# A change to a kernel

A Trainium2 kernel in Tile. Each change is traced through the code before it is run; then its result is given, and at the end why.

## The inputs

From the reference program:

~~~python
D_MODEL = 1024
BATCH = 1
SEQ = 512
DEPTH = 1
DEC_BATCH = 8
DEC_SEQ = 1
PAST_LEN = 1024
PAGE_SIZE = 128
D_MIX = D_MODEL
D_A = D_MIX // 2
D_B = D_MIX - D_A
H_A = 4
DV_A = D_A // H_A
DK_A = DV_A // 2
GATE_RANK = 16
GATE_TEMP = 16.0
GLA_CHUNK = 64
H_B = 8
HD_B = D_B // H_B
DILATED_GROUPS = ((128, 1), (512, 4), (2048, 16))
WINDOW = 2048
ATTN_BLOCK = 128
N_BUCKETS = 32
MAX_EXACT = 16
MAX_DISTANCE = 2048
LN_EPS = 1e-5
RMS_EPS = 1e-6
DEEPNORM_ALPHA = (2.0 * DEPTH) ** 0.25
DEEPNORM_BETA = (8.0 * DEPTH) ** -0.25
SPLITS = (H_A * DK_A, H_A * DK_A, D_A, GATE_RANK, D_A, D_B, D_B, D_B, D_B)
D_IN = 256 + 256 + 512 + 16 + 512 + 512 + 512 + 512 + 512
kernel_name = "hymba_gla_dilated_swa_deepnorm_step"
F32 = jnp.float32
_drawn_inputs = setup_inputs
def setup_inputs(seed: int = 0) -> dict:
    key = jax.random.key(seed)
    ks = jax.random.split(key, 14)
    w_past = min(WINDOW, PAST_LEN)
    x_prompt = jax.random.normal(ks[0], (BATCH, SEQ, D_MODEL), F32)
    x_sample = jax.random.normal(ks[1], (DEC_BATCH, DEC_SEQ, D_MODEL), F32)
    state_gla = 0.5 * jax.random.normal(ks[2], (DEPTH, DEC_BATCH, H_A, DK_A, DV_A), F32)
    cache_k_win = jax.random.normal(ks[3], (DEPTH, DEC_BATCH, w_past, H_B, HD_B), F32)
    cache_v_win = jax.random.normal(ks[4], (DEPTH, DEC_BATCH, w_past, H_B, HD_B), F32)
    col_scale = np.ones((D_IN,), np.float32)
    offs = np.cumsum((0,) + SPLITS)
    col_scale[offs[2]:offs[3]] = DEEPNORM_BETA
    col_scale[offs[7]:offs[8]] = DEEPNORM_BETA
    w_in = jax.random.normal(ks[5], (DEPTH, D_MODEL, D_IN), F32) * (D_MODEL ** -0.5) * jnp.asarray(col_scale)
    w_alpha2 = jax.random.normal(ks[6], (DEPTH, GATE_RANK, H_A * DK_A), F32) * (GATE_RANK ** -0.5)
    b_alpha = 0.1 * jax.random.normal(ks[7], (DEPTH, H_A * DK_A), F32)
    gla_norm_g = 1.0 + 0.02 * jax.random.normal(ks[8], (DEPTH, DV_A), F32)
    w_out = jax.random.normal(ks[9], (DEPTH, D_MIX, D_MODEL), F32) * (D_MIX ** -0.5) * DEEPNORM_BETA
    ln_g = 1.0 + 0.02 * jax.random.normal(ks[10], (DEPTH, D_MODEL), F32)
    ln_b = 0.02 * jax.random.normal(ks[11], (DEPTH, D_MODEL), F32)
    rel_bias = 0.5 * jax.random.normal(ks[12], (N_BUCKETS, H_B), F32)
    return {"x_prompt": x_prompt, "x_sample": x_sample, "state_gla": state_gla,
            "cache_k_win": cache_k_win, "cache_v_win": cache_v_win,
            "w_in": w_in, "w_alpha2": w_alpha2, "b_alpha": b_alpha, "gla_norm_g": gla_norm_g,
            "w_out": w_out, "ln_g": ln_g, "ln_b": ln_b, "rel_bias": rel_bias}
def setup_inputs(seed=0):
    import zlib
    import numpy as np
    out = dict(_drawn_inputs(seed))
    spreads = {}
    factors = {'cache_k_win': 3.086, 'gla_norm_g': 8.0, 'ln_g': 2.857, 'ln_b': 2.83, 'rel_bias': 5.071}
    for name, (base, spread) in spreads.items():
        noise = np.random.default_rng([zlib.crc32(name.encode()), seed]).standard_normal(out[name].shape)
        drawn = base * np.exp(spread * noise) if base else spread * noise
        out[name] = __import__('jax').numpy.asarray(drawn.astype(out[name].dtype))
    for name, factor in factors.items():
        out[name] = (out[name] * factor).astype(out[name].dtype)
    return out
~~~

## The kernel

This version passes the check below. Parts that the changes do not touch are left out, as marked.

~~~python
import math
from collections import defaultdict
from contextlib import ExitStack
import numpy as np
import concourse.bass as bass
import concourse.tile as tile
from concourse import mybir
from concourse._compat import with_exitstack
F32 = mybir.dt.float32
F32R = mybir.dt.float32r
I32 = mybir.dt.int32
BF16 = mybir.dt.bfloat16
U8 = mybir.dt.uint8
# ... lines 14 to 16 left out
P = 128
DM = 1024
KT = DM // P
NP = 512
NB = 8
NT = NP + NB
TW = (NP // 2 + NB, NP // 2)
TS = (slice(0, TW[0]), slice(TW[0], NT))
TT = NP // P
Q0, QN = (0, P, TW[0], TW[0] + P), (P, P + NB, P, P)
HA, HB = 4, 8
GW = 256
# ... lines 29 to 35 stand in the diff
C_ID = 0
C_ONE = 128
C_BLK = 129
C_E2 = 131
C_PN = 259
# ... lines 41 to 46 stand in the diff
T_W = T_D + 258
N_WARM = 8
SLOTS = dict(
    g=27,
    w=6, r=2,
    sv=4,
    pt=4,
    t2=3, st=3,
# ... lines 55 to 63 left out
class Op:
    made = 0
    def __init__(self, eng, fn, args, kw):
        self.eng, self.fn, self.args, self.kw = eng, fn, args, kw
        Op.made += 1
        aps = [x for x in args if isinstance(x, bass.AP)]
        extra = [x for x in kw.values() if isinstance(x, bass.AP)]
        self.writes, self.reads = [aps[0]], aps[1:] + [x for k, x in kw.items() if isinstance(x, bass.AP) and k != "accum_out"]
        if "accum_out" in kw:
            self.writes.append(kw["accum_out"])
        if fn == "tensor_tensor_reduce":
            self.writes.append(self.reads.pop())
        n = max(size(x) for x in aps + extra)
        psum = any(x.tensor.space == bass.MemoryType.PSUM for x in aps)
        self.mode = None
# ... lines 79 to 119 left out
        self.name, self.eng, self.free = name, eng, 0.0
        self.port_from = self.port_to = self.last = 0.0
        self.mode, self.cells = None, {}
    def __getattr__(self, fn):
        return lambda *args, **kw: Op(self, fn, args, kw)
class Need:
    def __init__(self, tag, name, shape, dt=F32, spare=0):
        self.tags, self.name, self.shape, self.dt, self.spare = (tag,) if isinstance(tag, str) else tag, name, shape, dt, spare
class Pair:
    def __init__(self, *needs):
        self.needs = needs
class Batch(list):
    eng, mode, cells, port, gap = (property(lambda self, n=n: getattr(self[0], n)) for n in ("eng", "mode", "cells", "port", "gap"))
    cost = property(lambda self: sum(x.cost for x in self))
class At:
    def __init__(self, name, n=1):
        self.name, self.n = name, n
# ... lines 137 to 141 left out
class Plan:
    def __init__(self, nc):
        self.engines = {n: Engine(n, e) for n, e in (("PE", nc.tensor), ("DVE", nc.vector), ("ACT", nc.scalar),
                                                     ("POOL", nc.gpsimd), ("SP", nc.sync))}
# ... lines 146 to 151 left out
    def add(self, gen, prio):
        self.seq += 1
        self.tasks.append(Task(gen, prio, self.seq))
    def mark(self, name):
        self.marks[name] += 1
    def share(self, x, n):
        self.shares[x.tensor.name] = n
    def free(self, *xs):
        for x in xs:
            name = x.tensor.name
            self.shares[name] = self.shares.get(name, 1) - 1
            if self.shares[name] == 0:
                last = {}
                for (_, eng), end in self.uses.pop(name, {}).items():
                    last[eng] = max(last.get(eng, 0.0), end)
                tag, (pool, t, _) = self.slot_of.pop(name)
                self.slots[tag].append((pool, t, last))
# ... lines 169 to 191 left out
        for write, aps in ((False, op.reads), (True, op.writes)):
# ... lines 193 to 279 left out
        eng.free = max(eng.free, end)
# ... lines 281 to 287 left out
        for write, aps in ((False, op.reads), (True, op.writes)):
# ... lines 289 to 293 left out
def trunk(ctx: ExitStack, tc: tile.TileContext, xT, xp, xs, state, ck, cv, w_in, wab, gnorm,
          w_out, ln_g, ln_b, rel_bias, c_f, c_m, c_t,
          y_p, y_s, st_p, st_s, kw_p, vw_p, kw_s, vw_s):
    nc = tc.nc
    PS = bass.MemoryType.PSUM
    Op.made = 0
    plan = Plan(nc)
    T, V, S, G, D = (plan.engines[n] for n in ("PE", "DVE", "ACT", "POOL", "SP"))
# ... lines 302 to 305 left out
    for tag, n in SLOTS.items():
        plan.pool(tag, n, buf)
    for tag, n in BANKS.items():
        plan.pool(tag, n, acc)
    mark, free, add = plan.mark, plan.free, plan.add
    def bank(tag, name):
        return Need(tag, name, [P, 512])
    def cst(name, shape, dt=F32):
        return const.tile(shape, dt, name=name)
    def rsqrt(o, x, scale, eps, between=None):
        t = yield Need("m", "newton", [P, size(x)])
        t = t[:x.ap[0][1]]
        yield V.tensor_scalar(x, x, scale, eps, op0=ALU.mult, op1=ALU.add)
        yield S.activation(o, x, AF.Ln)
        yield S.activation(o, o, AF.Exp, scale=-0.5)
        if between:
            add(between, 5)
            yield S.activation(t, o, AF.Square)
            yield S.mul(t, t, x)
            yield S.activation(t, t, AF.Copy, scale=-0.5, bias=1.5)
            yield S.mul(o, o, t)
        else:
            yield V.tensor_tensor(t, o, o, op=ALU.mult)
            yield V.tensor_tensor(t, t, x, op=ALU.mult)
            yield V.tensor_scalar(x, o, -0.5, None, op0=ALU.mult)
            yield V.scalar_tensor_tensor(o, t, -3.0, x, op0=ALU.add, op1=ALU.mult)
        free(t)
    def copy(o, x):
        return V.tensor_copy(o, x), S.copy(o, x)
    def split(raw, hi, lo):
        yield S.copy(hi, raw)
        yield V.tensor_tensor(lo, raw, hi.bitcast(F32), op=ALU.subtract)
# ... lines 338 to 353 stand in the diff
    vnt, vat = cst("vnt", [P, 4, NB]), cst("vat", [P, 4, NB])
    lt = cst("lt", [P, 2, 64])
    o_pv, o_bs, o_as = cst("o_pv", [P, 4, NB]), vnt, cst("o_as", [P, NB * HA])
    yts = lt[:, 0, :].rearrange("p (m b) -> p m b", b=NB)
    ga_s, gb_s = cst("ga_s", [P, 4, NB]), cst("gb_s", [P, 4, NB])
    tabr = dram.tile([HB, T_R, T_P], F32, name="tabr")
    vad = dram.tile([NB, 512], F32, name="vad")
    qsd = dram.tile([NB, 512], F32, name="qsd")
    psd_s = dram.tile([64, 256], F32, name="psd_s")
    B = {}
    def make(key, need, n=1):
        B[key] = yield need
        if n > 1:
            plan.share(B[key], n)
        mark(key)
    class Group:
# ... lines 370 to 377 left out
        def load(self, i):
# ... lines 379 to 381 left out
            yield D.dma_start(raw, rows.rearrange("(k p) n -> p k n", p=P))
            raws.append((self, i, raw))
            mark("raw")
        def part(self, name):
            tags = ("w",)
            if self.src is w_out:
                tags += ("sv",) * (plan.marks["sample"] == 2) + ("pt",) * (plan.marks["ob1"] == HB) + ("g",)
            return (yield Need(tags, name + self.name, [P, self.kk, self.w], F32R, spare=tags[-1] == "g"))
        def split(self, i, raw):
            a = yield from self.part(f"hi{i}_")
            b = yield from self.part(f"lo{i}_")
            self.tiles.append((a, b))
# ... lines 394 to 405 left out
    names = [("ka", 2, P), ("qa", 2, P), ("qb", 4, P), ("kb", 4, P), ("vb", 2, GW), ("gb", 4, P), ("va", 2, GW), ("ga", 4, P)]
# ... lines 407 to 415 left out
        for j in range(n):
            yield At("raw", j + 1)
            g, i, raw = raws[j]
            yield from g.split(i, raw)
    xh, xl, xraw, xt = [], [], [], []
    zw = plan.alloc(Need("t1", "zw", [P, KT, 32]))
    wz = plan.alloc(Need("t1", "wz", [P, 256]))
# ... lines 423 to 428 stand in the diff
    FIRST = (("x", 0, TS[0]), ("w", 0, 1), ("x", 0, TS[1]), ("w", 1, 2), ("x", 1), ("w", 2, 4), ("x", 2), ("x", 3),
             ("w", 4, 6), ("x", 4), ("x", 5), ("w", 6, 8), ("x", 6), ("x", 7))
    ka_raw = []
    def first_loads():
        za = w_in[:, OFF["za"]:OFF["za"] + 16].rearrange("(k p) n -> p k n", p=P)
        for n, a, *b in FIRST:
            if n == "x":
                c = b[0] if b else slice(0, NT)
                if a % 2 == 0 and c.start == 0:
                    xraw.append((yield Need("g", f"x_raw{a}", [P, 2, NT])))
                yield D.dma_start(xraw[a // 2][:, a % 2, c], xT[a * P:(a + 1) * P, c])
            else:
                if a % 4 == 0:
                    ka_raw.append((yield Need("r", f"raw_ka{a}", [P, 4, GW])))
                rows = w_in[a * P:b[0] * P, OFF["ka"]:OFF["ka"] + GW]
                yield D.dma_start(ka_raw[a // 4][:, a % 4:a % 4 + b[0] - a, :], rows.rearrange("(k p) n -> p k n", p=P))
            mark("first")
        yield D.dma_start(zw[:, :, :16], za)
        mark("zw")
        yield D.dma_start(cf, c_f[:, :C_E2])
        add(weight_loads(), 3)
        B["rb_raw"] = yield Need("t1", "rb_raw", [64, NB, HB])
        for i in range(2):
            yield D.dma_start(B["rb_raw"][i * 32:i * 32 + 32], rel_bias[:, None, :].to_broadcast([32, NB, HB]))
        yield D.dma_start(cm_w, c_m)
        mark("const")
        yield D.dma_start(gn, gnorm)
    ka_hl = []
    def first_splits():
        for j, (n, a, *b) in enumerate(FIRST):
            yield At("first", j + 1)
            if n == "x":
                c = b[0] if b else slice(0, NT)
                if a % 2 == 0 and c.start == 0:
                    for l in (xh, xl):
                        y = yield Need("g", f"xx{a}", [P, 2, NT], F32R)
                        xt.append(y)
# ... lines 466 to 468 left out
            else:
                if a % 4 == 0:
                    hl = []
                    for x in ("hi", "lo"):
                        hl.append((yield Need("w", f"{x}_ka{a}", [P, 4, GW], F32R)))
                    ka_hl.append(hl)
# ... lines 475 to 478 left out
                r = slice(a % 4, a % 4 + b[0] - a)
# ... lines 480 to 537 left out
        ps = yield bank("t", "ps_rows")
# ... lines 539 to 556 left out
    def dense():
# ... lines 558 to 587 left out
        for x in ("qh0", "ql0", "qh1", "ql1"):
            yield from make(x, Need("g", x, [P, 4, 256], F32R), 4)
        for i in range(4):
            yield from feature(groups[f"qb{i}"], parts("q", q_s, i, 0.125))
        for i in range(4):
            yield from make(f"kp{i}", Need("g", f"kp{i}", [P, 2, 512], F32R), 2)
            yield from feature(groups[f"kb{i}"], parts("k", k_s, i, 1.0))
        for i in range(2):
            for u in range(2):
                yield from make(f"vhl{i}{u}", Need("g", f"vhl{i}{u}", [P, 2, 4, 2, 64], F32R))
            yield from token(groups[f"vb{i}"], *vb_into(i))
        yield from gates("gb", gb_s)
        for u in range(2):
            yield from make(f"va{u}", Need("g", f"va{u}", [P, 2, 512]))
        for i in range(2):
            yield from token(groups[f"va{i}"], *va_into(i))
        yield from gates("ga", ga_s)
        free(*xt)
        for t in range(TT):
# ... lines 607 to 612 left out
        for t, c, w in ((2, 0, 512), (2, 512, 512), (3, 0, 512), (3, 512, GW), (3, 768, GW)):
            yield from out_unit(t, c, w)
    def gate_decay(pz):
        zT = yield Need("t1", "zT", [P, QN[1]])
        yield At("const")
        yield V.tensor_reduce(one16, ident.rearrange("p (j r) -> p j r", r=32)[:, :, 16], axis=AX.X, op=ALU.add)
# ... lines 619 to 621 left out
        la = yield Need("g", "la", [P, 2 * NP + 2 * NB])
        b = yield Need("g", "b", [P, 2 * NP])
        B["b"] = b
        plan.share(b, 3)
        zp = yield Pair(*(bank(("s", "t"), f"ps_z{j}") for j in range(TT)))
        yield Batch(T.matmul(zp[j][:, m * QN[1]:m * QN[1] + QN[j]], wz[j * 32:j * 32 + 32, m * P:m * P + P], zT[j * 32:j * 32 + 32, :QN[j]],
                             start=m == 0, stop=m == 1, skip_group_check=True) for m in range(2) for j in range(TT))
        free(zT, wz)
        zv = [x[:, :2 * QN[1]].rearrange("p (m t) -> p m t", m=2) for x in zp]
        lv, bv = (x[:, :2 * NP].rearrange("p (m t) -> p m t", m=2) for x in (la, b))
        ls = la[:, 2 * NP:].rearrange("p (m b) -> p m b", m=2)
        parts_ = [(zv[j][:, :, :P], lv[:, :, j * P:j * P + P], lv[:, :, j * P:j * P + P]) for j in range(TT)]
        parts_.append((zv[1][:, :, P:], ls, la_s))
        for j in (0, 1, 4, 2, 3):
            z, o, to = parts_[j]
            yield S.activation(o, z, AF.Abs)
            yield S.activation(o, o, AF.Exp, scale=-1.0)
            yield S.activation(o, o, AF.Ln, bias=1.0)
            yield V.scalar_tensor_tensor(to, z, 0.0, o, op0=ALU.min, op1=ALU.subtract)
            if j == 4:
                mark("la_s")
                continue
# ... lines 644 to 650 stand in the diff
        yield At("const")
        tab = dram.tile([HB, T_P], F32, name="tab")
        raw = yield Need("g", "ct_raw", [66, T_D])
        yield D.dma_start(raw, c_t[:, :T_D])
        ct = yield Need("g", "ct", [66, T_D], F32R)
        yield V.tensor_copy(ct, raw)
        free(raw)
        tsb = yield Need("g", "tsb", [HB, T_P])
        yield V.memset(tsb[:, T_D:], NEG)
        yield At("rb")
        pt = yield bank("t", "ps_tab")
        yield T.matmul(pt[:HB, :T_D], rb[:, 0, :], ct, start=True, stop=True)
        yield copy(tsb[:, :T_D], pt[:HB, :T_D])
        free(pt)
        yield D.dma_start(tab, tsb)
        free(ct, tsb)
        yield D.dma_start(tabr, tab[:, None, :].to_broadcast([HB, T_R, T_P]))
        mark("tab")
    def gla_levels():
        yield At("b")
        for n in ("ks0", "ks1", "near"):
            yield At("zero_" + n)
        b, qa, ka = B["b"], B["qa"], B["ka"]
        B["qs"] = yield Need("g", "qs", [P, 2, 2, NP // 2])
        made = []
        for li, h in enumerate(LEVELS):
            W = NP // (2 * h)
            bv = b.rearrange("p (w x) -> p w x", x=2 * h)
            d = yield Need("g", f"d{h}", [P, 2 * NP])
            yield V.tensor_tensor(d.rearrange("p (w x) -> p w x", x=2 * h), bv,
                                  bv[:, :, h - 1:h].to_broadcast([P, 2 * W, 2 * h]), op=ALU.subtract)
            dv = d.rearrange("p (m w u h) -> p m w u h", m=2, u=2, h=h)
            yield S.activation(dv[:, :, :, 1, :], dv[:, :, :, 1, :], AF.Exp, scale=1.0 / 16)
            if h > 1:
                yield S.activation(dv[:, :, :, 0, :], dv[:, :, :, 0, :], AF.Exp, scale=-1.0 / 16)
            yield At("ka_done", 4)
            yield At("qa_done", 4)
            yield At("level", li // 2)
            qv = qa.rearrange("p m (w u h) -> p m w u h", u=2, h=h)
            kv = ka.rearrange("p m (w u h) -> p m w u h", u=2, h=h)
            qs, ks = B["qs"][:, li % 2], B[f"ks{li % 2}"]
            yield V.tensor_tensor(qs.rearrange("p m (w h) -> p m w h", h=h), qv[:, :, :, 1, :], dv[:, :, :, 1, :], op=ALU.mult)
            if h > 1:
                yield V.tensor_tensor(ks.rearrange("p m (w u h) -> p m w u h", u=2, h=h)[:, :, :, 0, :],
# ... lines 695 to 739 stand in the diff
        yield At("ka_done", 4)
        yield At("qa_done", 4)
        yield At("const")
        qk = yield Need("g", "qk", [P, 2, NP])
        yield V.tensor_tensor(qk, B["qa"], B["ka"], op=ALU.mult)
        free(B["ka"])
        for cc in range(2):
            ps = yield bank("t", "ps_dg")
            for i in range(4):
                c, m = cc * 2 + i // 2, i % 2
                yield T.transpose(ps[:, i * P:i * P + P], qk[:, m, c * P:c * P + P], ident)
            yield V.tensor_reduce(dg[:, cc * 8:cc * 8 + 8], ps.rearrange("p (i d) -> p i d", d=64), axis=AX.X, op=ALU.add)
            free(ps)
        free(qk)
        mark("dg")
    def gla_state():
        yield At("b")
# ... lines 757 to 769 stand in the diff
            ps = yield bank("t", "ps_kt")
            for c in range(TT):
                yield T.transpose(ps[:, c * P:c * P + P], kd[:, m, c * P:c * P + P], ident)
            yield copy(kt[:, m].rearrange("p c t -> p (c t)"), ps)
# ... lines 774 to 853 stand in the diff
            if n == "q":
                h, l = (B[f"q{x}{u}"][:, m, :] for x in "hl")
            else:
                h, l = (B[f"kp{m}"][:, x, u * 256:u * 256 + 256] for x in range(2))
            yield S.mul(h, ps[:, :256], scale)
            yield V.scalar_tensor_tensor(l, ps[:, :256], scale, h.bitcast(F32), op0=ALU.mult, op1=ALU.subtract)
            if u == 0:
                yield S.mul(own[:, m, :], ps[:, 256:TW[0]], scale)
# ... lines 862 to 868 left out
    def keys_out(ps, m, u):
        if m % 2 + u == 0:
            yield from make(f"kw{m // 2}", Need("g", f"kw{m // 2}", [P, 2, NP]))
# ... lines 872 to 875 left out
    def keys_store():
        yield At("kw", 8)
        yield At("y0_done", 1)
        for i in range(2):
            kw = B[f"kw{i}"].rearrange("p m (b j) -> p m b j", j=32)
            for m in range(2):
                for a in range(4):
                    c = (2 * i + m) * P + a * 32
                    yield D.dma_start(kw_p[:, c:c + 32].rearrange("(b i) j -> i b j", i=32), kw[a * 32:a * 32 + 32, m])
            free(B[f"kw{i}"])
    def sample_v(x, n, out):
# ... lines 887 to 889 left out
        yield D.dma_start(out, rows)
        free(rows)
        mark(n + "_out")
    def va_into(i):
        def evac_f(ps, f):
            c = slice(i * GW + f * P, i * GW + f * P + P)
            yield copy(vat[:, 2 * i + f, :], ps[:, GW:TW[0]])
# ... lines 897 to 899 left out
            yield copy(B["va0"][:, :, c], ps[:, :GW].rearrange("p (t c) -> p t c", t=2))
            mark("va_done")
            free(ps)
        def evac(ps, t):
            yield copy(B["va1"][:, t - 2, i * GW:i * GW + GW], ps)
# ... lines 905 to 945 left out
    def scores(m, pi, qt):
# ... lines 947 to 958 left out
        every = [(v, q) for v in range(2) for q in (qt if own else qt[:1])]
        pr = yield Pair(*(Need("pr", f"pr{2 * m + v}{q}", [P, (q + 1) * P if own else n]) for v, q in every))
        ps = yield Pair(*(bank(("s", "d"), f"ps_s{2 * m + v}{q}") for v, q in every))
        pr, ps = ({(v, q): z[every.index((v, q if own else qt[0]))] for v in range(2) for q in qt} for z in (pr, ps))
# ... lines 963 to 974 left out
        ps, pr = ps_all[:, cols], pr_all[:, cols]
# ... lines 976 to 980 left out
        mx, sums = ms[:, 0:1], ms[:, 1:2]
        yield V.tensor_tensor_reduce(pr, ps, strip[:, w - n:], -1.0, 3.0e38, ALU.add, ALU.min, mx)
        free(ps_all, strip)
        yield S.activation(pr, pr, AF.Exp, bias=mx, scale=-1.0, accum_out=sums)
        yield V.reciprocal(sums, sums)
        yield V.tensor_scalar(pr, pr, sums, None, op0=ALU.mult), S.mul(pr, pr, sums)
# ... lines 987 to 1009 left out
    def weighted(h, pi):
# ... lines 1011 to 1020 left out
        pv = yield bank(("s", "t"), f"ps_pv{h}{pi}")
# ... lines 1022 to 1066 left out
        yield V.tensor_tensor(prod, q_rows, k_rows, op=ALU.mult)
# ... lines 1068 to 1080 left out
        ps = yield bank("t", "ps_sl")
# ... lines 1082 to 1088 left out
        yield V.tensor_reduce(mx_s, sl_, axis=AX.X, op=ALU.max, negate=True)
        p_s = yield Need("t2", "p_s", [64, 257])
        yield S.activation(p_s, sl_, AF.Exp, bias=mx_s, accum_out=sum_s)
        free(ps)
        yield V.reciprocal(sum_s, sum_s)
        yield V.tensor_scalar(p_s, p_s, sum_s, None, op0=ALU.mult)
# ... lines 1095 to 1105 left out
        yield V.tensor_tensor(o_bs, o_bs, o_pv, op=ALU.add)
# ... lines 1107 to 1129 left out
    def sample_gla():
# ... lines 1131 to 1133 left out
        yield S.activation(a_s, la_s, AF.Exp, scale=1.0 / 16)
# ... lines 1135 to 1141 left out
        for i in range(2):
# ... lines 1143 to 1159 left out
            s4s.append(s4)
        og = yield bank(("s", "t"), "ps_og")
        yield Batch(T.matmul(og[j % 4 * 32:j % 4 * 32 + 32, :P], qx[:, j * 32:j * 32 + 32], s4s[j // 8][:, j // 2 % 4, j % 2, :],
                             start=j < 4, stop=j >= 12, skip_group_check=True) for j in range(16))
        free(qx, *s4s)
        o_r = yield Need("t1", "o_r", [P, P])
        yield copy(o_r, og[:, :P])
        free(og)
        sq = yield Need("t1", "sq_r", [P, P])
        ss, rs = cst("ss_s", [P, 1]), cst("rs_s", [P, 1])
        yield S.activation(sq, o_r, AF.Square, accum_out=ss)
        free(sq)
        yield from rsqrt(rs, ss, 1.0 / P, RMS_EPS)
        yield V.tensor_scalar(o_r, o_r, rs, None, op0=ALU.mult)
        ps = yield bank("t", "ps_ort")
        yield T.transpose(ps[:, :P], o_r, ident)
        free(o_r)
        for d in range(2):
            yield copy(o_as.rearrange("p (c d m u) -> p c d m u", d=2, m=2, u=2)[:, :, d],
# ... lines 1179 to 1182 left out
    def gate_into(n, own, m):
        def evac(ps, u):
# ... lines 1185 to 1187 left out
            yield S.activation(sg, ps[:, :n_u], AF.Exp, scale=-1.0)
            yield S.activation(sg, sg, AF.Ln, bias=1.0)
            yield S.activation(sg, sg, AF.Exp, scale=-1.0)
            yield V.tensor_tensor(B[f"{n}{u}"][:, m, :], ps[:, :256], sg[:, :256], op=ALU.mult)
            mark(f"{n}{u}{m}")
            mark(f"{n}{u}_done")
            if u == 0:
                yield V.tensor_tensor(own[:, m, :], ps[:, 256:n_u], sg[:, 256:], op=ALU.mult)
# ... lines 1196 to 1198 left out
    def mix_tiles(n, u):
        if n == "a":
            yield At(f"ga{u}_done", 4)
# ... lines 1202 to 1205 left out
        for x in "hl":
            yield from make(f"m{x}{n}{u}", Need("g", f"m{x}{n}{u}", [P, 4, TW[u]], F32R))
    def mix_a(u, j):
        yield At(f"oa_done{2 * u + j}")
        yield At(f"mla{u}")
        yield At(f"ga{u}_done", 4)
        ga, oa = B[f"ga{u}"], B[f"oa{u}"]
        tl = slice(j * P, j * P + P)
# ... lines 1214 to 1221 stand in the diff
        mark(f"mix_a{u}")
        if plan.marks[f"mix_a{u}"] == 2:
            free(ga)
    def mix_b(u, m):
        yield At(f"ob{u}{m}", 2)
        yield At(f"gb{u}{m}")
        yield At(f"mlb{u}")
        gb = B[f"gb{u}"][:, m, :]
        yield V.tensor_tensor(gb, gb, B[f"obT{u}{m}"], op=ALU.mult)
        free(B[f"obT{u}{m}"])
        yield from split(gb, B[f"mhb{u}"][:, m, :GW], B[f"mlb{u}"][:, m, :GW])
        mark(f"mix_b{u}{m}")
        mark(f"mix_b{u}")
        if plan.marks[f"mix_b{u}"] == 4:
            free(B[f"gb{u}"])
    def mix_sample_a():
# ... lines 1238 to 1241 left out
        yield V.scalar_tensor_tensor(gas, o_as.rearrange("p (b h) -> p b h", h=HA), gn, gas, op0=ALU.mult, op1=ALU.mult)
        yield from split(ga_s, B["mha0"][:, :, GW:], B["mla0"][:, :, GW:])
        mark("mix_sa")
    def mix_sample_b():
# ... lines 1246 to 1248 left out
        yield V.tensor_tensor(gb_s, gb_s, o_bs, op=ALU.mult)
        yield from split(gb_s, B["mhb0"][:, :, GW:], B["mlb0"][:, :, GW:])
        mark("mix_sb")
    def ln_rows():
        yield At("y0_done", 1)
        for n, src in (("gamma", ln_g), ("beta", ln_b)):
            B[n] = yield Need("g", n, [P, DM])
            yield D.dma_start(B[n], src.to_broadcast([P, DM]))
            mark("ln")
    def residual(t):
# ... lines 1259 to 1264 left out
        B["stats", t] = cst(f"stats{t}", [P, 4, 6])
        yield D.dma_start(y, xp[t * P:t * P + P, :])
        mark(f"y{t}")
    def out_unit(t, c, w):
        u, tl, cs = t // 2, slice((t % 2) * P, (t % 2) * P + P), slice(c % 512, c % 512 + w)
        g = wo[c // 512]
        ps = yield bank("d", f"ps_y{t}{c // GW}")
        for k in range(KT):
            yield g.at(k)
            yield At(f"mix_b{u}{k}") if k < 4 else At(f"mix_a{u}", t % 2 + 1)
            mh, ml = (B[f"m{x}{'ba'[k // 4]}{u}"][:, k % 4, tl] for x in "hl")
# ... lines 1276 to 1279 left out
        ps = []
# ... lines 1281 to 1313 left out
    def out_evac(t, g, ps):
        yield At(f"y{t}")
        y, st = B["y", t], B["stats", t]
# ... lines 1317 to 1324 left out
    def residual_sample():
# ... lines 1326 to 1334 left out
        ps = yield bank("t", "ps_ys")
# ... lines 1336 to 1338 left out
        sums, rstd = cst("sums_s", [64, 2]), cst("rstd_s", [64, 1])
        yield V.tensor_reduce(sums[:, 0:1], y, axis=AX.X, op=ALU.add)
        ps = yield bank("t", "ps_ms")
# ... lines 1342 to 1345 left out
        sq = yield Need("t1", "sq_s", [64, P])
        yield S.activation(sq, y, AF.Square, accum_out=sums[:, 1:2])
        free(sq)
        ps = yield bank("t", "ps_vs")
# ... lines 1350 to 1353 left out
        yield V.scalar_tensor_tensor(y, y, rstd, gamma, op0=ALU.mult, op1=ALU.mult)
        yield V.tensor_tensor(y, y, beta, op=ALU.add)
        yield D.dma_start(by_tile(y_s, KT), y)
        free(w)
    def norm(t):
        y, st = B["y", t], B["stats", t]
# ... lines 1360 to 1376 left out
    warm = plan.alloc(Need("t1", "warm", [P, 512], BF16))
    nc.vector.memset(warm, 0.0)
    warm_ps = plan.alloc(bank("t", "warm_ps"))
# ... lines 1380 to 1412 left out
    with tc.manual_schedule():
        plan.run()
    assert plan.issued == Op.made, (plan.issued, Op.made)
def bucket(dist):
    d = np.maximum(dist.astype(np.float32), np.float32(1.0))
    lg = np.float32(16) + np.log(d / np.float32(16)) / np.float32(math.log(128.0)) * np.float32(16)
    return np.where(dist < 16, dist, np.minimum(lg.astype(np.int32), 31))
def count(dist):
    c = (dist <= 128).astype(int) + ((dist % 4 == 0) & (dist <= 512)) + ((dist % 16 == 0) & (dist <= 2048))
    return np.where(dist < 0, 0, c)
def constants():
    f = np.zeros((P, C_W), np.float32)
    p = np.arange(P)
    f[:, C_ID:C_ID + P] = np.eye(P)
    f[:, C_ONE] = 1.0
    f[:, C_BLK:C_BLK + 2] = (p[:, None] // 64) == np.arange(2)[None]
    r = np.arange(64)
    f[:64, C_E2:C_E2 + P] = (r[:, None] % 2) == (p[None] // 64)
    col = np.arange(32)
# ... lines 1432 to 1439 stand in the diff
    keys = np.concatenate([128 - k, np.where(k < 96, 512 - 4 * k, 1024 - 16 * (k - 96)), [0, 0]])
    dist = np.concatenate([511 - np.arange(T_D), keys])
    t = np.zeros((66, T_W), np.float32)
    c = count(dist)
    t[bucket(np.maximum(dist, 0)), np.arange(T_W)] = 1.0
    t[32:64] = t[0:32]
# ... lines 1446 to 1452 stand in the diff
def kernel(x_prompt, x_sample, state_gla, cache_k_win, cache_v_win, w_in, w_alpha2, b_alpha, gla_norm_g,
           w_out, ln_g, ln_b, rel_bias):
    import concourse.bacc as _bacc
    import concourse.tile as _tile
    from concourse import mybir as _mybir
    from concourse.bass_utils import run_bass_kernel_spmd as _run
    A = np.asarray
    xp, xs = A(x_prompt).reshape(512, 1024), A(x_sample).reshape(8, 1024)
    wa2, ba = A(w_alpha2).reshape(16, 256), A(b_alpha).reshape(1, 256)
    f, m, t = constants()
    def keys(c):
        c = A(c).reshape(8, 1024, 512)
        c = np.concatenate([c[:, 896:], c[:, 512:896:4], c[:, 0:512:16]], axis=1)
        return c.reshape(8, 2, 128, 512).transpose(0, 2, 1, 3)
    def values(c):
        c = keys(c).transpose(0, 2, 1, 3).reshape(8, 256, 4, 128)
        return c.transpose(0, 3, 2, 1).reshape(8, 128, 2, 512)
    ins = {
        "xT": np.concatenate([xp[:256], xs, xp[256:]], axis=0).T, "xp": xp, "xs": xs,
        "state": A(state_gla).reshape(2048, 128), "ck": keys(cache_k_win), "cv": values(cache_v_win),
        "w_in": A(w_in).reshape(1024, D_IN), "wab": np.concatenate([wa2] * 6 + [ba] * 2, axis=0),
        "gnorm": A(gla_norm_g).reshape(128, 1), "w_out": A(w_out).reshape(1024, 1024),
        "ln_g": A(ln_g).reshape(1, 1024), "ln_b": A(ln_b).reshape(1, 1024), "rel_bias": A(rel_bias).reshape(32, 8),
# ... lines 1476 to 1479 left out
    for name, a in ins.items():
        a = np.ascontiguousarray(a)
        arrays[f"in_{name}_dram"] = a
        args.append(nc.dram_tensor(f"in_{name}_dram", a.shape, _mybir.dt.from_np(a.dtype), kind="ExternalInput").ap())
    for i, (shape, _) in enumerate(_OUTS):
        args.append(nc.dram_tensor(f"out_{i}_dram", shape, F32, kind="ExternalOutput").ap())
# ... lines 1486 to 1488 left out
    return tuple(r.results[0][f"out_{i}_dram"].reshape(s) for i, (_, s) in enumerate(_OUTS))
~~~

## The check

Each version is built for the chip and then run in the instruction-level simulator with its race detector on. The run must end, and the outputs must be finite and agree with the reference within bounds. A version can fail by a data race, a semaphore race, a deadlock, NaN or inf, wrong values, a read of memory that it has not written, or a refusal by the build. The simulator fills memory that was never written with NaN and refuses most reads of bytes that still belong to an earlier tile. Tile gives a tile its slot at its first write; tiles of one tag take their slots in the order in which the code first writes them, while other ready work may be reordered; a deadlock over slots is found when the kernel is built. The race detector takes semaphore waits and drains, with what follows from them, as order. Queue order serves between TensorE's matmuls and transposes, except in the row-tile case below; on another engine it does not order a compute instruction's write after an earlier compute instruction's read, whatever the distance. It also counts as data races, when nothing orders them, two engines on one PSUM bank and 32-partition quadrant, reads included; two matmuls from different row tiles of one tiling mode into one bank and quadrant; and two Pool instructions in which different Q7 cores both read or both write the same 16 partitions, the cores being counted from each operand's start partition. A wait on an engine's compute instruction covers its earlier compute instructions. Most reads of SBUF or PSUM bytes last written under another tensor's name are refused, padding included.

## Change 1, to the kernel above

~~~diff
--- before.py
+++ after.py
@@ -29,7 +29,9 @@
 ALPHA = 2.0 ** 0.25
 LN_EPS = 1e-5
 RMS_EPS = 1e-6
-LEVELS = (32, 16, 8, 4, 2, 1, 64)
+LEVELS = (32, 16, 8, 4, 2, 1)
+CH = 64
+NC = NP // CH
 NEG = -1.0e30
 OFF = dict(qa=0, ka=256, va=512, za=1024, ga=1040, qb=1552, kb=2064, vb=2576, gb=3088)
 D_IN = 3600
@@ -41,6 +43,7 @@
 C_LN = 291
 C_AV = 355
 C_W = 419
+C_M = len(LEVELS) * 32 + CH
 T_P = 640
 T_R = 23
 T_D = 512
@@ -338,16 +341,17 @@
     cf = cst("cf", [P, C_E2])
     ident = cf[:, C_ID:C_ID + P]
     one = cf[:, C_ONE:C_ONE + 1]
-    ones = one.to_broadcast([P, P])
     blk = cf[:, C_BLK:C_BLK + 2]
-    cm_w = cst("cm", [P, (len(LEVELS) - 1) * 8], I32)
-    cm = cm_w.bitcast(U8).rearrange("p (l t) -> p l t", t=32)
+    cm_w = cst("cm", [P, C_M // 4], I32)
+    cm = cm_w.bitcast(U8)[:, :len(LEVELS) * 32].rearrange("p (l t) -> p l t", t=32)
+    cm_d = cm_w.bitcast(U8)[:, len(LEVELS) * 32:]
     gn = cst("gn", [P, 1])
+    keep = cst("keep", [P, P])
     rb = cst("rb", [66, NB, HB], F32R)
     ka_s, qa_s = cst("ka_s", [P, 2, NB]), cst("qa_s", [P, 2, NB])
     la_s = cst("la_s", [P, 2, NB])
     dg = cst("dg", [P, TT * HA])
-    el = cst("el", [P, 2, TT])
+    el = cst("el", [P, 2, NC])
     ssq, rmss = cst("ssq", [P, TT * HA]), cst("rmss", [P, TT * HA])
     q_s, k_s = cst("q_s", [P, 4, NB]), cst("k_s", [P, 4, NB])
     q_rows = cst("q_rows", [32, P])
@@ -423,6 +427,8 @@
     one16 = cst("one16", [P, 1])
     def clear():
         yield V.memset(wz, 0.0)
+        yield V.memset(keep, 1.0)
+        yield V.memset(keep[:, CH:CH + 1], 0.0)
         yield G.memset(zw, 0.0)
         for j in range(4):
             yield S.dma_start(wz[j * 32:j * 32 + 18], wab[80:98])
@@ -644,7 +650,7 @@
             if j != 1:
                 free(zp[j])
             for m in range(2):
-                yield V.tensor_tensor_scan(bv[:, m, j * P:j * P + P], ones, lv[:, m, j * P:j * P + P], 0.0, ALU.mult, ALU.add)
+                yield V.tensor_tensor_scan(bv[:, m, j * P:j * P + P], keep, lv[:, m, j * P:j * P + P], 0.0, ALU.mult, ALU.add)
         free(zp[1], la)
         mark("b")
     def bias_table():
@@ -695,45 +701,34 @@
                                       kv[:, :, :, 0, :], dv[:, :, :, 0, :], op=ALU.mult)
             free(d)
             made.append((li, h, ks if h > 1 else ka, qs))
-            if li % 2 or h == 64:
+            if li % 2:
                 add(gla_level(made), 22)
                 made = []
         free(b)
-        for h2 in range(2):
-            x = yield Need("g", f"att{h2}", [P, 8, P])
-            yield G.memset(x[64:, :, :64], 0.0)
-            B[f"att{h2}"] = x
-        mark("att_new")
-        yield At("level", (len(LEVELS) + 1) // 2)
+        yield At("level", len(LEVELS) // 2)
         free(*(B[n] for n in ("ks0", "ks1", "qs", "ka")))
         mark("levels_out")
         yield At("level_done", 2 * len(LEVELS))
-        for r in (0, 64):
-            for h2 in range(2):
-                yield copy(B[f"att{h2}"][r:r + 64, :, r:r + 64], B["near"][r:r + 64, h2])
-        free(B["near"])
+        yield At("dg")
+        for h2 in range(2):
+            yield V.copy_predicated(B["near"][:, h2], cm_d[:, None, :].to_broadcast([P, 8, CH]),
+                                    dg.rearrange("p (c u) -> p c u", u=2)[:, :, h2:h2 + 1].to_broadcast([P, 8, CH]))
         mark("att")
     def gla_level(made):
-        h = made[0][1]
-        w = max(h, 32)
-        ps = yield Pair(*(bank("s", f"ps_l{h}{h2}") for h2 in range(2)))
+        w = 32
+        ps = yield Pair(*(bank("s", f"ps_l{made[0][1]}{h2}") for h2 in range(2)))
         yield Batch(T.matmul(ps[h2][j * 64:j * 64 + 64, (i * 8 + c * 2 + m) * w:(i * 8 + c * 2 + m) * w + w],
                              ks[h2 * 64:h2 * 64 + 64, m, c * P + j * 64:c * P + j * 64 + 64],
                              qs[h2 * 64:h2 * 64 + 64, m, c * 64 + j * w:c * 64 + j * w + w], start=True, stop=True)
                     for i, (_, _, ks, qs) in enumerate(made)
-                    for c in range(TT) for m in range(2) for j in range(64 // w) for h2 in range(2))
+                    for c in range(TT) for m in range(2) for j in range(2) for h2 in range(2))
         mark("level")
-        if h == 64:
-            yield At("att_new")
         for h2 in range(2):
             for i, (li, h, _, _) in enumerate(made):
                 x = ps[h2][:, i * 8 * w:(i + 1) * 8 * w].rearrange("p (c w) -> p c w", w=w)
-                if h == 64:
-                    yield copy(B[f"att{h2}"][:64, :, 64:], x[:64])
-                else:
-                    o = B["near"][:, h2].rearrange("p c (w u h) -> p c w u h", u=2, h=h)[:, :, :, 1, :]
-                    mk = cm[:, li, :].rearrange("p (w h) -> p w h", h=h)[:, None].to_broadcast([P, 8, 32 // h, h])
-                    yield V.copy_predicated(o, mk, x.rearrange("p c (w h) -> p c w h", h=h))
+                o = B["near"][:, h2].rearrange("p c (w u h) -> p c w u h", u=2, h=h)[:, :, :, 1, :]
+                mk = cm[:, li, :].rearrange("p (w h) -> p w h", h=h)[:, None].to_broadcast([P, 8, 32 // h, h])
+                yield V.copy_predicated(o, mk, x.rearrange("p c (w h) -> p c w h", h=h))
                 mark("level_done")
             free(ps[h2])
     def gla_diagonal():
@@ -757,13 +752,13 @@
         yield At("ka_done", 4)
         yield At("qb", 8)
         b, ka = B["b"], B["ka"]
-        bw = b.rearrange("p (c t) -> p c t", t=P)
+        bw = b.rearrange("p (c t) -> p c t", t=CH)
         kd = yield Need("g", "kd", [P, 2, NP])
-        kdw = kd.rearrange("p m (c t) -> p (m c) t", t=P)
-        yield V.tensor_tensor(kdw, bw[:, :, P - 1:P].to_broadcast([P, 2 * TT, P]), bw, op=ALU.subtract)
+        kdw = kd.rearrange("p m (c t) -> p (m c) t", t=CH)
+        yield V.tensor_tensor(kdw, bw[:, :, CH - 1:CH].to_broadcast([P, 2 * NC, CH]), bw, op=ALU.subtract)
         yield S.activation(kd, kd, AF.Exp, scale=1.0 / 16)
         yield V.tensor_tensor(kd, kd, ka, op=ALU.mult)
-        yield S.activation(el.rearrange("p m c -> p (m c)"), bw[:, :, P - 1], AF.Exp, scale=1.0 / 16)
+        yield S.activation(el.rearrange("p m c -> p (m c)"), bw[:, :, CH - 1], AF.Exp, scale=1.0 / 16)
         free(b, ka)
         kt = yield Need("g", "kt", [P, 2, TT, P])
         for m in range(2):
@@ -774,80 +769,85 @@
             free(ps)
         free(kd)
         yield At("va_done", 2 * TT)
-        st = B["st"] = yield Need("g", "st_all", [P, TT, 2, P])
-        plan.share(st, 3)
-        kv = yield Pair(*(bank("s", f"ps_kv{cc}") for cc in range(2)))
-        yield Batch(T.matmul(kv[c // 2][u * 64:u * 64 + 64, (c % 2 * 2 + m) * P:(c % 2 * 2 + m) * P + P], kt[:, m, c, u * 64:u * 64 + 64],
-                             B[f"va{c // 2}"][:, c % 2, (2 * m + u) * P:(2 * m + u) * P + P], start=True, stop=True)
-                    for c in range(TT) for m in range(2) for u in range(2))
-        for cc, ps in enumerate(kv):
+        for i in range(2):
+            yield from make(f"st{i}", Need("g", f"st{i}", [P, TT, 2, P]), 2)
+        plan.share(B["st0"], 3)
+        st = [B[f"st{n // TT}"][:, n % TT] for n in range(NC)]
+        for cc in range(2):
+            kv = yield Pair(*(bank("s", f"ps_kv{cc}{j}") for j in range(2)))
+            yield Batch(T.matmul(kv[j][u * 64:u * 64 + 64, (i * 2 + m) * P:(i * 2 + m) * P + P],
+                                 kt[j * CH:j * CH + CH, m, 2 * cc + i, u * 64:u * 64 + 64],
+                                 B[f"va{cc}"][j * CH:j * CH + CH, i, (2 * m + u) * P:(2 * m + u) * P + P], start=True, stop=True)
+                        for i in range(2) for m in range(2) for j in range(2) for u in range(2))
             for i in range(2):
-                c = cc * 2 + i
-                if c == 0:
-                    yield copy(st[:, 0].rearrange("p m v -> p (m v)"), ps[:, :256])
-                else:
-                    for m in range(2):
-                        yield V.scalar_tensor_tensor(st[:, c, m, :], st[:, c - 1, m, :], el[:, m, c:c + 1],
-                                                     ps[:, (i * 2 + m) * P:(i * 2 + m) * P + P], op0=ALU.mult, op1=ALU.add)
-                mark("st")
-            free(ps)
+                for j in range(2):
+                    n = (2 * cc + i) * 2 + j
+                    x = kv[j][:, i * GW:i * GW + GW]
+                    if n == 0:
+                        yield copy(st[0].rearrange("p m v -> p (m v)"), x)
+                    else:
+                        for m in range(2):
+                            yield V.scalar_tensor_tensor(st[n][:, m, :], st[n - 1][:, m, :], el[:, m, n:n + 1],
+                                                         x[:, m * P:m * P + P], op0=ALU.mult, op1=ALU.add)
+                    mark("st")
+            free(*kv)
         free(kt)
-        yield D.dma_start(st_p.rearrange("(m p) v -> p m v", p=P), st[:, TT - 1])
-        free(st)
+        yield D.dma_start(st_p.rearrange("(m p) v -> p m v", p=P), st[NC - 1])
+        free(B["st0"], B["st1"])
     def gla_queries():
         yield At("b")
         yield At("att")
         qa = B["qa"]
         e = yield Need("g", "eq", [P, 2, NP])
-        yield At("dg")
         for m in range(2):
-            yield S.activation(e[:, m, P:], B["b"].rearrange("p (m t) -> p m t", m=2)[:, m, P:], AF.Exp, scale=1.0 / 16)
-            yield V.tensor_tensor(qa[:, m, P:], e[:, m, P:], qa[:, m, P:], op=ALU.mult)
+            yield S.activation(e[:, m, CH:], B["b"].rearrange("p (m t) -> p m t", m=2)[:, m, CH:], AF.Exp, scale=1.0 / 16)
+            yield V.tensor_tensor(qa[:, m, CH:], e[:, m, CH:], qa[:, m, CH:], op=ALU.mult)
         free(B["b"], e)
         mark("qd")
         yield At("va_done", 2 * TT)
-        for h2 in range(2):
-            plan.share(B[f"att{h2}"], 2)
+        plan.share(B["near"], 2)
         for u in range(2):
             yield from make(f"oa{u}", Need("g", f"oa{u}", [P, 2, 512]), 2)
             add(gla_out(u), 26 + u)
     def gla_out(u):
-        yield At("st", 2 * u + 1)
-        yield At("dg")
-        va, att, qd = B[f"va{u}"], [B[f"att{h2}"] for h2 in range(2)], B["qa"]
+        yield At("st", 4 * u + 3)
+        va, near, qd = B[f"va{u}"], B["near"], B["qa"]
+        st = [B[f"st{n // TT}"][:, n % TT] for n in range(4 * u + 3)]
         ps = yield Pair(*(bank("s", f"ps_oa{u}{h2}") for h2 in range(2)))
-        po = {(h2, j, m): ps[h2][:, (2 * j + m) * P:(2 * j + m) * P + P] for h2 in range(2) for j in range(2) for m in range(2)}
-        mm = Batch(T.matmul(po[h2, j, m], att[h2][:, (2 * u + j) * 2 + m, :], va[:, j, (m * 2 + h2) * P:(m * 2 + h2) * P + P],
-                            start=j + m == 0, stop=False, skip_group_check=True) for h2 in range(2) for j in range(2) for m in range(2))
-        mm += [T.matmul(po[h2, j, m], qd[h2 * 64:h2 * 64 + 64, m, (2 * u + j) * P:(2 * u + j) * P + P],
-                        B["st"][h2 * 64:h2 * 64 + 64, 2 * u + j - 1, m, :], start=False, stop=j + m == 2, skip_group_check=True)
-               for j in range(2) for m in range(2) for h2 in range(2) if u + j]
+        po = {(h2, i, m): ps[h2][:, (2 * i + m) * P:(2 * i + m) * P + P] for h2 in range(2) for i in range(2) for m in range(2)}
+        def half(h2, i, m, j):
+            g = (j + h2) % 2 * CH
+            return po[h2, i, m][g:g + CH]
+        every = [(i, m, h2, j) for i in range(2) for m in range(2) for h2 in range(2) for j in range(2)]
+        mm = Batch(T.matmul(half(h2, i, m, j), near[j * CH:j * CH + CH, h2, (2 * u + i) * 2 + m, :],
+                            va[j * CH:j * CH + CH, i, (m * 2 + h2) * P:(m * 2 + h2) * P + P],
+                            start=i + m == 0, stop=False, skip_group_check=True) for i, m, h2, j in every)
+        for i, m, h2, j in every:
+            n = 4 * u + 2 * i + j
+            if n:
+                mm.append(T.matmul(half(h2, i, m, j), qd[h2 * 64:h2 * 64 + 64, m, n * CH:n * CH + CH],
+                                   st[n - 1][h2 * 64:h2 * 64 + 64, m, :], start=False, stop=i + m == 2, skip_group_check=True))
         yield mm
-        free(qd, B["st"], *att)
-        plan.share(va, 2)
+        free(qd, near, va, B["st0"])
+        if u:
+            free(B["st1"])
         for h2 in range(2):
             plan.share(ps[h2], 2)
-        for j in range(2):
-            add(gla_head(u, j, ps, po), 26 + u + j / 2)
+        for i in range(2):
+            add(gla_head(u, i, ps, po), 26 + u + i / 2)
     def gla_head(u, j, ps, po):
         c = 2 * u + j
-        oc, va = B[f"oa{u}"][:, j, :], B[f"va{u}"]
+        oc = B[f"oa{u}"][:, j, :]
         sq = yield Need("t2", "sq", [P, 512])
-        for h2 in range(2):
-            for m in range(2):
-                hd = m * 2 + h2
-                sl = slice(hd * P, hd * P + P)
-                i = c * 4 + hd
-                yield V.scalar_tensor_tensor(oc[:, sl], va[:, j, sl], dg[:, i:i + 1], po[h2, j, m], op0=ALU.mult, op1=ALU.add)
-                yield S.activation(sq[:, sl], oc[:, sl], AF.Square, accum_out=ssq[:, i:i + 1])
-            free(ps[h2])
-        free(sq, va)
-        rms = rmss[:, c * 4:c * 4 + 4]
-        yield from rsqrt(rms, ssq[:, c * 4:c * 4 + 4], 1.0 / P, RMS_EPS)
-        for hd in range(HA):
-            sl = slice(hd * P, hd * P + P)
-            r = rms[:, hd:hd + 1]
-            yield V.tensor_scalar(oc[:, sl], oc[:, sl], r, None, op0=ALU.mult), S.mul(oc[:, sl], oc[:, sl], r)
+        heads = [(h2, m, c * 4 + m * 2 + h2, slice((m * 2 + h2) * P, (m * 2 + h2) * P + P)) for m in range(2) for h2 in range(2)]
+        for h2, m, i, sl in heads:
+            yield S.activation(sq[:, sl], po[h2, j, m], AF.Square, accum_out=ssq[:, i:i + 1])
+        free(sq)
+        yield from rsqrt(rmss[:, c * 4:c * 4 + 4], ssq[:, c * 4:c * 4 + 4], 1.0 / P, RMS_EPS)
+        for h2, m, i, sl in heads:
+            r = rmss[:, i:i + 1]
+            yield V.tensor_scalar(oc[:, sl], po[h2, j, m], r, None, op0=ALU.mult), S.mul(oc[:, sl], po[h2, j, m], r)
+        free(*ps)
         mark(f"oa_done{c}")
     def parts(n, own, m, scale):
         def evac(ps, u):
@@ -1214,8 +1214,9 @@
         ps = yield bank("t", "ps_oat")
         for hd in range(HA):
             yield T.transpose(ps[:, hd * P:hd * P + P], oa[:, j, hd * P:hd * P + P], ident)
-        yield V.scalar_tensor_tensor(ga[:, :, tl], ps.rearrange("p (h t) -> p h t", t=P), gn, ga[:, :, tl],
-                                     op0=ALU.mult, op1=ALU.mult)
+        gv, pv = (x.rearrange("p (m v) t -> p m v t", v=2) for x in (ga[:, :, tl], ps.rearrange("p (h t) -> p h t", t=P)))
+        for h2, to, of in ((0, slice(0, P), slice(0, P)), (1, slice(0, CH), slice(CH, P)), (1, slice(CH, P), slice(0, CH))):
+            yield V.scalar_tensor_tensor(gv[:, :, h2, to], pv[:, :, h2, of], gn, gv[:, :, h2, to], op0=ALU.mult, op1=ALU.mult)
         free(ps)
         yield from split(ga[:, :, tl], B[f"mha{u}"][:, :, tl], B[f"mla{u}"][:, :, tl])
         free(oa)
@@ -1432,8 +1433,8 @@
     f[:64, C_PN:C_PN + 32] = (r[:, None] // 8 == col[None] % 8) & ((r[:, None] % 8) // 2 == col[None] // 8)
     f[:32, C_LN:C_LN + 64] = (col[:, None] % 8 == r[None] // 8) & (col[:, None] // 8 == (r[None] % 8) // 2)
     f[:64, C_AV:C_AV + 64] = (r[:, None] % 8 == r[None] % 8) / DM
-    m = np.zeros((P, len(LEVELS) - 1, 32), np.uint8)
-    for i, h in enumerate(LEVELS[:-1]):
+    m = np.zeros((P, len(LEVELS), 32), np.uint8)
+    for i, h in enumerate(LEVELS):
         w = np.arange(32) // h
         m[:, i, :] = (p[:, None] % 64 >= 2 * h * w[None]) & (p[:, None] % 64 < 2 * h * w[None] + h)
     k = np.arange(P)
@@ -1446,7 +1447,8 @@
     lc = np.where(c > 0, np.log(np.maximum(c, 1).astype(np.float64)), NEG).astype(np.float32)
     t[65] = (lc.view(np.uint32) & np.uint32(0xfffff000)).view(np.float32)
     t[64] = ((lc - t[65]).view(np.uint32) & np.uint32(0xfffff000)).view(np.float32)
-    return f, m.reshape(P, -1).view(np.int32), t
+    m = np.concatenate([m.reshape(P, -1), p[:, None] % CH == np.arange(CH)], axis=1).astype(np.uint8)
+    return f, np.ascontiguousarray(m).view(np.int32), t
 _OUTS = [((512, 1024), (1, 512, 1024)), ((8, 1024), (8, 1, 1024)), ((256, 128), (1, 1, 4, 64, 128)),
          ((2048, 128), (1, 8, 4, 64, 128)), ((512, 512), (1, 1, 512, 8, 64)), ((512, 512), (1, 1, 512, 8, 64)),
          ((8, 512), (1, 8, 1, 8, 64)), ((8, 512), (1, 8, 1, 8, 64))]
~~~

### Trace

1. Hunks in order.
- `LEVELS` loses 64; `CH = 64`, `NC = 8`.
- `C_M = 6*32 + 64 = 256` bytes.
- `ones` goes; `cm_w` becomes [128, 64] I32 with `cm` on bytes 0..191 and `cm_d` on 192..255; new `keep` [128,128]; `el` grows to [128,2,8].
- `clear`: two VectorE memsets on `keep`.
- The scan reads `keep` in place of `ones`.
- `gla_levels`, `gla_level`: `att0/att1` and the h=64 level go; the diagonal is written into `near` by `copy_predicated`.
- `gla_state`, decay: chunks of 64.
- `gla_state`, state: tiles `st0`, `st1` (tag "g"), two pairs of "s" banks, K=64 matmuls.
- `gla_queries`, `gla_out`, `gla_head`: `near` is the stationary operand; half-tile outputs; heads are normalised from PSUM.
- `mix_a`: three gate instructions, halves swapped for h2=1.
- `constants`: mask for six levels plus the diagonal mask.

2. Constants. `m` is [128, 192] plus 64 columns, 256 bytes, 64 int32, equal to `cm_w`. The old mask also had six levels, with the same content. `cm_d[p,t]` is 1 where p%64 == t.

3. `keep`. Two consecutive VectorE writes overlap at column 64. Tile tracks write-after-write on a tile, so they are ordered. In the scan, state = keep*state + la. At column 64 the state restarts, and each 128 block starts from 0.0, so `b` is a cumulative sum per 64 tokens. The level differences use windows of 2h ≤ 64 aligned inside a chunk and keep their values. Is `keep` written before the scan is issued? The scan follows the matmul on `wz`, whose DMAs come after these memsets in the same `clear` task. No printed mark gates `wz`.

4. Level counts. Groups are added at li = 1, 3, 5, so `mark("level")` fires 3 times, matching `At("level", 3)`. `level_done` fires 2*2*3 = 12 = 2*6. With w=32, columns run to (1*8+7)*32+32 = 512, and j in range(2) equals the old 64//32. Frees of `ka`: levels, diagonal and state, unchanged. `At("dg")` moved into `gla_levels`; `gla_diagonal` waits only on ka, qa and const, so no cycle arises.

5. Diagonal into `near`. `near[:, h2]` is [128, 8, 64], index c*2+m. The rows are keys, since `ks` is the lhsT, and the columns are queries within the chunk. `dg` is filled from bank position i with c = cc*2+i//2, m = i%2, reduced over 64, so the index is c*4+m*2+h2. The view `(c u)` with u=2 gives (c*2+m, h2), which matches. The partition is the token in the 128 tile, and the mask places it at column p%64. The lower triangle holds the zeros gated by `At("zero_near")`. Both inputs start at partition 0 in SBUF, and the stride-0 mask has the form of `mk`. The data operand is a stride-0 view of 8x64 elements, the same shape as the output.

6. State matmuls. Row tile j (partitions j*64) writes bank `kv[j]`; column tile u writes partitions u*64. Different row tiles never share a bank. Columns reach (1*2+1)*128+128 = 512. Chunk n = (2cc+i)*2+j: cc=0 gives 0..3, cc=1 gives 4..7, taken in order. `el[:, m, n]` comes from `bw[:, :, 63]`, index m*8+n, matching `p (m c)`. For n=4, `st1[:,0]` reads `st0[:,3]`, written the step before. Each instruction has one PSUM input.

7. Share counts. `st0` has 3: state, `gla_out(0)`, `gla_out(1)`. `st1` has 2: state and `gla_out(1)`. `near` has 2. `qa` is freed by both `gla_out` calls as before. `va` was freed once per head under a share of 2; it is now freed once under the default of 1. `ps[h2]` has 2, one `free(*ps)` per head. `At("st", 3)` covers st[0..2], and u=0 reads n-1 ≤ 2. `At("st", 7)` covers st[6], and u=1 reads st[3..6]. Is `va` released before the state matmuls read it? `gla_out(0)` waits for st 3, after batch cc=0; `gla_out(1)` waits for st 7, after batch cc=1. Both reads are issued first.

8. `gla_out` row tiles. First part: row tile j, bank h2, partitions g = ((j+h2)%2)*64. Second part: row tile h2, same bank and partitions.
- h2=0, j=0: partitions 0-63, rows 0 then rows 0.
- h2=1, j=1: partitions 0-63, rows 64 then rows 64.
- h2=0, j=1: partitions 64-127 of bank 0, rows 64 then rows 0.
- h2=1, j=0: partitions 64-127 of bank 1, rows 0 then rows 64.

The swap lines up the lower halves only. In the upper halves, two different row tiles write one bank and quadrant. All these matmuls have K=64 and M=64, so they share one tiling mode. The old code paired K=128 matmuls with K=64 ones, which are different modes, so this pairing is new. The Trainium skill, "PSUM — Partial Sum Buffer", states that different row tiles cannot access one bank together, that software must synchronise them, and that such writes into one bank and quadrant raise a collision.

9. Does anything order them? For u=0 the first part ends with (1,1,1,0) and (1,1,1,1); (1,1,1,0) writes bank 1, partitions 64-127, from rows 0. The second part skips n=0 and begins with (0,0,0,1), bank 0, partitions 64-127, from rows 0, where (1,1,0,1) wrote from rows 64 three instructions earlier. All lie in one `Batch` on the TensorE queue. Tile gives two TensorE instructions queue order only, and the check does not accept queue order across row tiles of one tiling mode in one bank and quadrant. A wait on TensorE's own completion or an explicit drain between the parts would order them. The operand waits of the second part are on the VectorE or ScalarE writers of `qd` and `st`; none of those depends on the first part. The issue code of `Batch` is left out; no printed line adds such a wait. The two writes stay unordered: a race.

10. Accumulation bits. `start` is set at i+m == 0 for each (h2, j), once per bank and half, before the other columns; later columns overwrite on clear bits, and the second part adds. For n=0 nothing is added, which is right for a zero initial state. `i + m == 2` only sets `stop`.

11. `gla_head`. ScalarE squares `po`, then VectorE or ScalarE scales it. Heads j=0 and j=1 share both banks across two engines; Tile's bank tracking serialises same-bank pairs within a tensor. Both `ssq` and `po` are in swapped partition order for h2=1, consistently.

12. `mix_a`. For h2=1, token half j sits at partitions ((j+1)%2)*64, so after the transpose tokens 0-63 are in columns 64-127. The tuple `(1, slice(0, CH), slice(CH, P))` reads those columns, and the third tuple reads the rest. The values are consistent.

13. Weighing. Shapes, marks, shares and values close. "g" use stays about level: two `att` tiles go and one more state tile comes. The fault of steps 8 and 9 lies in the program order itself, on every schedule, and is met at `gla_out(0)`. A possible race in `gla_head` would come later and be of the same kind. The forecast is a data race reported on the `ps_oa` banks, partitions 64-127.

Verdict before the run: it fails with a data race (chance of passing: 22 in 100).

### Result

The version failed with a data race.

~~~text
PsumBankConflict: PSUM bank conflict (core 0): PE WRITE(ps_oa00_3296) and the earlier PE WRITE(ps_oa00_3296) both use PSUM bank 4, partitions 64-95, and nothing orders them: the earlier instruction is PE instruction #1842 and engine PE is only synchronized with PE instructions through #1783. PSUM collision: two Tensor Engine matmuls from different row tiles (stationary operands at SBUF partitions 64 and 0, tiling mode 64x64) write the same PSUM bank quadrant (partitions 64-127 and 64-127) without ordering. The PE array runs different row tiles of one tiling mode concurrently; on trn2 this is NRT error 1004 (PSUM_COLLISION) at 4 or more fp32 columns per matmul and silently wrong sums at 1-2 columns.
Prior Instruction I-3312 :  PE Matmult out=[dt.float32@ps_oa00_3296_set+33152:[[512, 64], [1, 128]]] in=[dt.float32@va0_2704_set+66304:[[1024, 64], [1, 128]], dt.float32@near_284_set+65728:[[1024, 64], [1, 64]]] start_tensor_calc=False stop_tensor_calc=False tile_size=(64, 64) tile_position=(64, 64) 
Current Instruction I-3315 :  PE Matmult out=[dt.float32@ps_oa00_3296_set+32768:[[512, 64], [1, 128]]] in=[dt.float32@st0_3104_set:[[1024, 64], [1, 128]], dt.float32@qa_337_set+64:[[1024, 64], [1, 64]]] start_tensor_calc=False stop_tensor_calc=False tile_size=(64, 64) tile_position=(0, 64) 
~~~

## Trying a fix

Steps 8 and 9 found it: I-3312 is the `near` x `va0` part on row tile 64, I-3315 the `qa` x `st0` part on row tile 0, both on `ps_oa00`, partitions 64-127. PE is synchronised only through #1783. A repair can make the second part wait for the first part's completion.

~~~diff
--- before.py
+++ after.py
@@ -823,4 +823,9 @@
                             va[j * CH:j * CH + CH, i, (m * 2 + h2) * P:(m * 2 + h2) * P + P],
                             start=i + m == 0, stop=False, skip_group_check=True) for i, m, h2, j in every)
+        yield mm
+        for h2 in range(2):
+            k = 8 * u + 4 * h2
+            yield V.tensor_copy(ssq[:, k:k + 4], ps[h2].rearrange("p (x v) -> p x v", v=P)[:, :, 0])
+        mm = Batch()
         for i, m, h2, j in every:
             n = 4 * u + 2 * i + j
~~~

Each VectorE copy reads one column of all four blocks of its bank, so it waits for the first part there, and the second part's writes wait for the copy. The copied values land in `ssq` columns of the same `u`, which `accum_out` later overwrites. No slot is added. Risks are a refusal of a read in the middle of an accumulation group, a tighter issue order, and a later fault that the race hid. A pass is more likely than not. Chance of passing: 73 in 100.

The patched version passed the check.

The pass confirms that the VectorE copies order the two parts of `gla_out`, and that a read in the middle of the group is accepted; the patched version was not run on a chip. It cures the fault. It gives up the overlap of the two parts within a bank: the lower halves, which need no order, wait as well. The printed code shows no other place to mend. Change 1 is kept whole.

## Why change 1 failed

Matmuls of one tiling mode from different row tiles may not write one PSUM bank and quadrant with only queue order between them. The message states this rule, and the Trainium skill, "PSUM — Partial Sum Buffer", reports the same collision on trn2, so a chip would be exposed too. Before the change the modes kept these lines outside the rule: the `att` matmuls were 128x128 and the `qd` matmuls 64x128.

The trace in hindsight. Steps 8 and 9 decided it: step 8 found the two row tiles on partitions 64-127 in one mode, and step 9 the missing order between the parts. The patched version supplies the completion wait that step 9 asked for by way of VectorE. Step 9 rested on the left-out issue code of `Batch`; the message settles it. Steps 3 (`keep` before the scan), 7 (original share of `qa`), 11 (bank tracking in `gla_head`) and the "g" estimate in step 13 rested on left-out lines or on the builder; the patched version keeps those lines, so they close for the check, the possible `gla_head` race included.

To carry over. When a change makes matmuls use only part of the array's rows, list tile size, operand start partition, bank and output quadrants for every matmul that writes the same banks, in one accumulation group or not, and look for two row tiles of one tiling mode on one bank and quadrant with only queue order between them.
